# A change to a kernel

A Trainium2 kernel in Tile. Each change is traced through the code before it is run; then its result is given, and at the end why.

## The inputs

From the reference program:

~~~python
D_MODEL = 1024
BATCH = 1
SEQ = 512
DEPTH = 1
N_META = 16
CHUNK = 128
PAD = CHUNK - N_META
RET_HEADS = 4
RET_DK = D_MODEL // RET_HEADS
RET_DV = 2 * RET_DK
SB_HEADS = D_MODEL // 64
SB_DH = 64
D_FF = -(-8 * D_MODEL // (3 * 256)) * 256
ROPE_BASE = 10000.0
NORM_EPS = 1e-6
GN_EPS = 1e-5
PROJ_SPLIT = (
    RET_HEADS * RET_DK,
    RET_HEADS * RET_DK,
    RET_HEADS * RET_DV,
    RET_HEADS * RET_DV,
    SB_HEADS * SB_DH,
    SB_HEADS * SB_DH,
    SB_HEADS * SB_DH,
    D_MODEL,
    D_MODEL,
)
PROJ_WIDTH = sum(PROJ_SPLIT)
HEAD_DIM = 64
MIX_WIDTH = D_MODEL
W_A = MIX_WIDTH // 2
W_B = MIX_WIDTH - W_A
N_HEADS_A = W_A // HEAD_DIM
N_HEADS_B = W_B // HEAD_DIM
CONV_A_WIDTH = 3
CONV_B_WIDTH = 31
IN_PROJ_WIDTH = 3 * W_A + 2 * W_B
D_FF_2 = ((8 * D_MODEL // 3 + 255) // 256) * 256
RMS_EPS = 1e-6
LN_EPS = 1e-5
_drawn_inputs = setup_inputs
def setup_inputs(seed=0):
    out = dict(first_inputs(seed))
    for name, value in second_inputs(seed + 1).items():
        if name != "x":
            out[name + "_2"] = value
    return out
def setup_inputs(seed=0):
    import zlib
    import numpy as np
    out = dict(_drawn_inputs(seed))
    spreads = {}
    factors = {'norm_mix_post': 2.669,
     'norm_ffn_pre': 2.716,
     'norm_ffn_post': 12.965,
     'conv_b_bias_2': 43.416,
     'ln_b_gain_2': 155.24,
     'ln_b_bias_2': 200.0,
     'pre_mix_norm_2': 4.566,
     'post_mix_norm_2': 15.38,
     'pre_ffn_norm_2': 3.675,
     'post_ffn_norm_2': 17.784,
     'meta_tokens_2': 2.678}
    for name, (base, spread) in spreads.items():
        noise = np.random.default_rng([zlib.crc32(name.encode()), seed]).standard_normal(out[name].shape)
        drawn = base * np.exp(spread * noise) if base else spread * noise
        out[name] = __import__('jax').numpy.asarray(drawn.astype(out[name].dtype))
    for name, factor in factors.items():
        out[name] = (out[name] * factor).astype(out[name].dtype)
    return out
~~~

## The kernel

This version passes the check below. Parts that the changes do not touch are left out, as marked.

~~~python
from contextlib import ExitStack
import numpy as np
import concourse.bass as bass
import concourse.tile as tile
from concourse import mybir
from concourse.masks import make_identity
F32 = mybir.dt.float32
F32R = mybir.dt.float32r
BF16 = mybir.dt.bfloat16
AF = mybir.ActivationFunctionType
ALU = mybir.AluOpType
PSUM = bass.MemoryType.PSUM
D = 1024
T = 512
NM = 16
L = T + NM
H_R = 4
# ... lines 18 to 23 stand in the diff
    return ("B", name, r0, nk, c0, ncol)
def _feat(name, c0):
# ... lines 26 to 37 stand in the diff
        if m < 8:
            p.append(_feat("w_in", GB + 128 * m))
    for h in range(H_R):
        for base in (RQ, RK):
            for d in range(2):
                p.append(_feat("w_in", base + 256 * h + 128 * d))
        if h > 0:
            for mm in range(4):
                p.append(("R", "w_ret_out", 512 * (h - 1), mm))
        for base in (RV, RG):
            for b in range(2):
                for kk in range(2):
                    p.append(_blk("w_in", 512 * kk, 4, base + 512 * h + 256 * b, 256))
    for mm in range(4):
        p += [_feat("w_in", GA + 256 * mm), _feat("w_in", GA + 256 * mm + 128)]
        p.append(("R", "w_ret_out", 512 * (H_R - 1), mm))
    for k in range(8):
        p.append(_blk("w_out", 128 * k, 1, 0, 1024))
    for f in range(FT):
        p.append(_feat("w_ffn_in", 128 * f))
        p.append(_feat("w_ffn_in", 2816 + 128 * f))
    for hf in range(2):
        for kk in range(11):
            p.append(_blk("w_ffn_out", 256 * kk, 2, 512 * hf, 512))
    for i in range(4):
        p.append(_feat("w_in_2", 1536 + 128 * i))
        p.append(_feat("w_in_2", 2048 + 128 * i))
    for i in range(4):
        p.append(_feat("w_in_2", 512 + 128 * i))
        p.append(_feat("w_in_2", 1024 + 128 * i))
        p.append(_feat("w_in_2", 128 * i))
    for k in range(8):
        p.append(_blk("w_out_2", 128 * k, 1, 0, 1024))
    for f in range(FT):
        p.append(_feat("w_gate_2", 128 * f))
        p.append(_feat("w_up_2", 128 * f))
    for hf in range(2):
        for kk in range(11):
            p.append(_blk("w_down_2", 256 * kk, 2, 512 * hf, 512))
    return p
def pack_weights(inputs, plan):
    out = np.empty((len(plan), 128, 1024), np.float32)
    for i, s in enumerate(plan):
        w = inputs[s[1]][0]
        if s[0] == "B":
            _, _, r0, nk, c0, ncol = s
            a = w[r0:r0 + 128 * nk, c0:c0 + ncol].reshape(nk, 128, ncol).transpose(1, 0, 2)
        else:
            _, _, r0, mm = s
            a = w[r0:r0 + 512, 256 * mm:256 * mm + 256].reshape(4, 128, 2, 128).transpose(1, 2, 0, 3)
        out[i] = a.reshape(128, 1024)
    return out
def shape_constants():
    half = D // H_R // 2
    inv = np.float32(10000.0) ** (-np.arange(half, dtype=np.float32) / np.float32(half))
    ang = (np.arange(L, dtype=np.float32)[None, :] * inv.astype(np.float32)[:, None]).astype(np.float32)
    rot = np.stack([np.cos(ang.astype(np.float64)), np.sin(ang.astype(np.float64))], 1).astype(np.float32)
# ... lines 95 to 99 left out
    s = np.arange(NM)[None, :, None]
    decm = np.exp(log_g * (t + NM - s)) * scale
    mask = np.where(np.arange(128)[None, :] >= np.arange(128)[:, None], -1e30, 0.0)
    return rot, dec.astype(np.float32), decm.astype(np.float32), mask.astype(np.float32)
class Order:
    def __init__(self):
        self.now, self.n, self.tasks = 0.0, 0, []
        self.clock, self.ready = {}, {}
    def op(self, engine, cost, outs, ins):
# ... lines 109 to 115 stand in the diff
        self.now += self.left(*tiles)
    def spawn(self, gen, delay=0.0):
        t = [self.now + delay, self.n, gen, False]
        self.n += 1
        self.tasks.append(t)
        return t
    def later(self, delay, fn):
        def gen():
            fn()
            return
            yield
        return self.spawn(gen(), delay)
    def _next(self):
        return min((t for t in self.tasks), key=lambda t: (t[0], t[1]), default=None)
    def tick(self):
        while True:
            t = self._next()
            if t is None or t[0] > self.now:
                return
            self._advance(t)
    def _advance(self, t):
        try:
            d = next(t[2])
            t[0] = self.now + max(d, 1.0)
# ... lines 140 to 142 left out
    def until(self, cond):
        while not cond():
            t = self._next()
            self.now = max(self.now, t[0])
            self._advance(t)
    def done(self, t):
        self.until(lambda: t[3])
class Engine:
    def __init__(self, engine, order, name):
        self.engine, self.order, self.name = engine, order, name
    def cost(self, op, out, ins, kw):
        n = 1
# ... lines 155 to 161 stand in the diff
        if self.name == "pool":
            return 470.0 if op == "tensor_tensor" else 60.0 + 0.5 * n
        sb = [x for x in ins if x.tensor.space != PSUM]
        m = max([n] + [int(np.prod(x.shape[1:])) for x in ins])
        if op in ("tensor_copy", "tensor_scalar") and len(sb) == len(ins):
            return 70.0 + 0.52 * m
        return 70.0 + 1.04 * m + (60.0 if op == "scalar_tensor_tensor" and len(sb) == len(ins) else 0.0)
    def __getattr__(self, op):
        f = getattr(self.engine, op)
# ... lines 171 to 178 left out
class Stream:
    def __init__(self, sync, act, vec, order, raw, pool_hi, pool_lo, src, plan, load_ahead):
        self.sync, self.act, self.vec, self.order, self.raw, self.pools, self.src, self.plan = sync, act, vec, order, raw, (pool_hi, pool_lo), src, plan
        self.load_ahead = load_ahead
        self.n_raw = self.n_split = self.n_got = 0
        self.raws, self.parts, self.place = {}, {}, {}
    def load(self, upto):
        while self.n_raw < min(upto, len(self.plan)):
            t = self.raw.tile([128, 1024], F32, tag="wr", name="wr")
            self.sync.dma_start(out=t, in_=self.src[self.n_raw])
            self.raws[self.n_raw] = t
            self.n_raw += 1
    def split(self, upto, wait=True):
        while self.n_split < min(upto, len(self.plan)):
            self.load(self.n_split + 1)
            n = self.n_split
            raw = self.raws.pop(n)
            pools = self.place.get(n, self.pools)
            hi = pools[0].tile([128, 1024], F32R, tag="wh", name="wh")
            lo = pools[1].tile([128, 1024], F32R, tag="wl", name="wl")
            self.act.activation(hi, raw, AF.Copy)
            def low(hi=hi, lo=lo, raw=raw):
                self.vec.tensor_tensor(lo, raw, hi.bitcast(F32), op=ALU.subtract)
            if wait:
                low()
            self.parts[n] = (hi, lo, None if wait else self.order.later(self.order.left(hi) - 100.0, low))
            self.n_split += 1
    def ahead(self, n):
        self.split(self.n_got + n, wait=False)
    def get(self, spec, ahead=2):
        assert self.plan[self.n_got] == spec, (self.plan[self.n_got], spec)
        self.split(self.n_got + 1)
        hi, lo, t = self.parts.pop(self.n_got)
        if t and not t[3]:
            self.order.tasks.remove(t)
            next(t[2], None)
            t[3] = True
        self.split(self.n_got + 1 + ahead, wait=False)
        self.load(self.n_split + self.load_ahead)
        self.n_got += 1
        self.order.need(hi)
        return hi, lo
def body(tc, io, plan):
    nc = tc.nc
    with ExitStack() as ctx:
        pers = ctx.enter_context(tc.tile_pool(name="pers", bufs=1))
        rawp = ctx.enter_context(tc.tile_pool(name="rawp", bufs=3))
        whp = ctx.enter_context(tc.tile_pool(name="whp", bufs=4))
        wlp = ctx.enter_context(tc.tile_pool(name="wlp", bufs=4))
        gpool = ctx.enter_context(tc.tile_pool(name="gpool", bufs=2))
        stat = ctx.enter_context(tc.tile_pool(name="stat", bufs=8))
        ctx.enter_context(tc.manual_schedule())
        od = Order()
        act, vec, pool, sync = (Engine(x, od, n) for x, n in (
            (nc.scalar, "act"), (nc.vector, "vec"), (nc.gpsimd, "pool"), (nc.sync, "dma")))
        ws = Stream(sync, act, vec, od, rawp, whp, wlp, io["w"], plan, 2)
        A = slice(None)
        def cs(c0, n):
# ... lines 237 to 243 stand in the diff
        def mm3(out, a, b, start, stop):
            mm(out, a[0], b[0], start, False)
            mm(out, a[0], b[1], False, False)
# ... lines 247 to 252 stand in the diff
        def split(hi, lo, src):
            act.activation(hi, src, AF.Copy)
            vec.tensor_tensor(lo, src, hi.bitcast(F32), op=ALU.subtract)
        def load_g(i):
            g = gpool.tile([128, 1024], F32, tag="g", name="g")
            sync.dma_start(out=g, in_=io["g"][i])
            return g
        def small(tag, n=1):
            return stat.tile([128, n], F32, tag=tag, name=tag)
        def rstd_var(v, P=128):
            r = small("rstd")
            pool.tensor_tensor(r[:P], v, mhalf[:P], op=ALU.pow)
            return r[:P]
        def rstd(ssq, n, eps, P=128):
            v = small("var")
            vec.tensor_scalar(v[:P], ssq, 1.0 / n, eps, op0=ALU.mult, op1=ALU.add)
            return rstd_var(v[:P], P)
        def add_ss(a, b, P=128):
            s = small("ssum")
            vec.tensor_tensor(s[:P], a, b, op=ALU.add)
            return s[:P]
        def to_hT(hn, P, col0, pspool, tag, extra=None):
            for hf in range(2):
                ps = pspool.tile([128, 512], F32, tag=tag, name="ps_t")
                v = ps.rearrange("p (k t) -> p k t", k=4)[:, :, 0:P]
                for k in range(4):
                    transpose(v[:, k, :], hn[:P, cs(512 * hf + 128 * k, 128)])
                ks = cs(4 * hf, 4)
                hi, lo = hT_hi[:, ks, cs(col0, P)], hT_lo[:, ks, cs(col0, P)]
                split(hi, lo, v)
                if extra is not None:
                    vec.tensor_copy(extra[:, ks, 0:P], hi.bitcast(F32))
                    vec.tensor_copy(extra[:, ks, 32:32 + P], lo.bitcast(F32))
        def pre_norm(x, P, g, col0, work, pspool, tag="t", extra=None):
            hn = work.tile([128, 1024], F32, tag="hn", name="hn", bufs=2)
            ss = []
            for hf in range(2):
                s = small("ssq%d" % hf)
                act.activation(hn[:P, cs(512 * hf, 512)], x[:, cs(512 * hf, 512)], AF.Square, accum_out=s[:P])
                ss.append(s[:P])
            r = rstd(add_ss(ss[0], ss[1], P), 1024, 1e-6, P)
            yield od.left(r) - 300.0
            for hf in range(2):
                c = cs(512 * hf, 512)
                vec.scalar_tensor_tensor(hn[:P, c], x[:, c], r, g[:P, c], op0=ALU.mult, op1=ALU.mult)
            yield od.left(hn) - 600.0
            to_hT(hn, P, col0, pspool, tag, extra)
# ... lines 300 to 304 left out
        def finish(c, first, src, t, g, dst, then):
# ... lines 306 to 309 left out
            yield od.left(r) - 300.0
            for i, p in enumerate((first[0], t)):
                d = dst[:, cs(512 * i, 512)]
                vec.scalar_tensor_tensor(d, p, r, d, op0=ALU.mult, op1=ALU.add)
            yield from then(c)
        def featT(w, outs, act, nk=8):
            wv = [x.rearrange("p (k c) -> p k c", c=128) for x in w]
            for ps, c0, n in outs:
                for k in range(nk):
                    od.tick()
                    mm3(ps, pr(wv, A, k, A), pr(act, A, k, cs(c0, n)), k == 0, k == nk - 1)
        def xfeat(spec, P, act=None, act0=NM):
            w = ws.get(spec)
            ps = P.tile([128, 512], F32, tag="mm", name="ps_x")
            featT(w, [(ps, act0, T)], act or hT)
            return ps
        def lfeat(spec, P):
            w = ws.get(spec)
            ps = [P.tile([128, 512], F32, tag="mm", name="ps_l") for _ in range(2)]
            featT(w, [(ps[0][:, 0:HALF], 0, HALF), (ps[1][:, 0:HALF], HALF, HALF)], hT)
            return [x[:, 0:HALF] for x in ps]
        def zeroed(tp, shape, n):
            ts = [tp.tile(shape, F32R, name="st%d" % i, tag="st%d_%d" % (i, shape[1])) for i in range(n)]
            for t in ts:
                pool.memset(t.bitcast(F32), 0.0)
            return ts
        def stack(t, hi2, lo, src):
# ... lines 337 to 356 stand in the diff
                    wk = pr(w[k // 4], A, k % 4, A)
                    if k:
                        mm(ps[0:16, 0:256], mst[:, k, 0:16], wk[1], False, False)
                    mm(ps[0:48, 0:256], mst[:, k, :], wk[0], k == 0, k == 7)
                    if not k:
                        mm(ps[0:16, 0:256], mst[:, k, 0:16], wk[1], False, False)
                ma = mwork.tile([16, 256], F32, tag="ma", name="ma")
                act.activation(ma, ps[32:48, 0:256], AF.Copy)
                mb = mwork.tile([16, 256], F32, tag="mb", name="mb")
                vec.tensor_tensor(mb, ma, ps[0:16, 0:256], op=ALU.add)
                emit_m(mb)
        mixer1 = ExitStack()
        mwork = mixer1.enter_context(tc.tile_pool(name="mwork", bufs=1))
        mst = mixer1.enter_context(tc.tile_pool(name="mstp", bufs=1)).tile([128, 8, 48], F32R, name="mst")
# ... lines 371 to 380 stand in the diff
        ident = pers.tile([128, 128], F32, name="ident")
        make_identity(nc, ident)
        mhalf = pers.tile([128, 1], F32, name="mhalf")
        pool.memset(mhalf, -0.5)
        pool.memset(mst.bitcast(F32), 0.0)
        hT_hi = pers.tile([128, 8, L], F32R, name="hT_hi")
        hT_lo = pers.tile([128, 8, L], F32R, name="hT_lo")
        hT = (hT_hi, hT_lo)
        ysb_stack = ExitStack()
        ysb, sgb, sgp = [], {}, []
        def open_ysb():
            p = ysb_stack.enter_context(tc.tile_pool(name="ysbp", bufs=1, side="right"))
            ysb.extend([p.tile([128, 8, 512], F32R, name="ysb_hi"), p.tile([128, 8, 512], F32R, name="ysb_lo")])
            sgp.append(ysb_stack.enter_context(tc.tile_pool(name="sgp", bufs=4, side="right")))
        def gate_b(m, pool):
            ps = xfeat(_feat("w_in", GB + 128 * m), pool)
            sgb[m] = sgp[0].tile([128, 512], F32, tag="sgb", name="sgb")
# ... lines 398 to 424 stand in the diff
                rows = cs(64 * hh, 64)
                W = NM + 128 * (i + 1)
                be = S.tile([128, L], F32, tag="be", name="be", bufs=4)
                om = S.tile([128, L + 2], F32, tag="om", name="om", bufs=2)
                for a0, a1 in ([(0, W)] if W <= 512 else [(HALF, L), (0, HALF)]):
                    z = PZ.tile([128, 512], F32, tag="z", name="z")
                    zz = z[:, 0:a1 - a0]
                    mm(zz, q[hh][:, cs(128 * i, 128)], k[hh][:, a0:a1], True, False)
                    if a1 == W:
                        mm(z[:, W - 128 - a0:W - a0], identb, maskb, False, False)
                    mm(zz, q[hh][rows, cs(128 * i, 128)], klo[rows, a0:a1], False, True)
# ... lines 436 to 442 left out
            def stage_b(hd, i, be):
                if i == 0:
                    st["aT"] = [S.tile([128, 1920], F32R, tag=n, name=n) for n in ("aT_hi", "aT_lo")]
                    st["tm"] = P.tile([128, 512], F32, tag="tm", name="tm")
                aT, tm = st["aT"], st["tm"]
                tr = P.tile([128, 512], F32, tag="tr", name="tr")
                for j in range(i + 1):
                    transpose(tr[:, cs(128 * j, 128)], be[:, cs(NM + 128 * j, 128)])
                transpose(tm[0:16, cs(128 * i, 128)], be[:, 0:NM])
                n = i + 1
                d = [x[:, 128 * i:128 * i + 384 * n].rearrange("p (j c) -> p j c", c=384)[:, :, 0:128] for x in aT]
                split(d[0], d[1], tr[:, 0:128 * n].rearrange("p (j c) -> p j c", c=128))
                if i == 3:
                    stack(aMs[hd % 2], 32, 64, tm[0:16, :])
# ... lines 457 to 472 stand in the diff
                y2 = st["y2"]
                act.activation(y2[rows], av[64:128], AF.Copy)
                vec.tensor_tensor(y2[rows], y2[rows], av[0:64], op=ALU.add)
                if hh == 1:
                    split(ysb[0][:, p], ysb[1][:, p], y2)
                st["heads"] = hd + 1
            def stick(spacing):
                units = [(hd, i) for hd in range(16) for i in range(4)]
                na, nb, started, bes = 0, 0, -1e9, {}
                free = {"z": 0.0, "tr": 0.0, "av": 0.0}
                heads = []
                while st["heads"] < 16:
                    if heads and od.left(*heads[0][1:]) == 0.0 and free["av"] <= od.now:
                        hd, aT = heads[0][0], heads.pop(0)[1:3]
                        stage_c(hd, aT)
                        free["av"] = od.clock["vec"] + 100.0
                    elif nb < na and od.left(bes[nb]) == 0.0 and free["tr"] <= od.now and len(heads) < 2:
# ... lines 490 to 492 left out
                        if i == 3:
                            heads.append((hd, st["aT"][0], st["aT"][1], aMs[hd % 2]))
                        nb += 1
                    elif (na < len(units) and na - nb < 4 and units[na][0] // 2 in qkv and started + spacing <= od.now
                          and free["z"] <= od.now):
                        started = od.now
                        bes[na] = stage_a(*units[na])
                        free["z"] = od.clock["act"] + 100.0
                        na += 1
                    yield 150.0
            maskf = SC.tile([128, 128], F32, name="maskf")
            sync.dma_start(out=maskf, in_=io["mask"])
            maskb = SC.tile([128, 128], BF16, name="maskb")
            vec.tensor_copy(maskb, maskf)
# ... lines 507 to 524 stand in the diff
                    act.activation(q[n][a], ps[a], AF.Copy)
                    vec.tensor_tensor(q[n][b], ps[a], q[n][a].bitcast(F32), op=ALU.subtract)
                k = [S.tile([128, L], F32R, tag="sk%d" % n, name="sk") for n in range(2)]
                klo = S.tile([128, L], F32R, tag="sklo", name="sklo")
                for i, ps in enumerate(lfeat(_feat("w_in", SK + 128 * p), P2)):
                    for n in range(2):
                        a, b, c = cs(64 * n, 64), cs(64 - 64 * n, 64), cs(HALF * i, HALF)
                        act.activation(k[n][a, c], ps[a], AF.Copy)
# ... lines 533 to 540 stand in the diff
        macc = mixer1.enter_context(tc.tile_pool(name="macc", bufs=1))
        msb = macc.tile([128, 8, 512], F32, name="msb")
        with tc.tile_pool(name="BP", bufs=4, space=PSUM) as BP:
            for m in range(8):
                ps = xfeat(_feat("w_sb_out", 128 * m), BP, act=ysb, act0=0)
                vec.tensor_tensor(msb[:, m], sgb.pop(m), ps, op=ALU.mult)
                if m < 4:
# ... lines 548 to 557 left out
        rot = R.tile([128, 2, L], F32, name="rot")
        sync.dma_start(out=rot, in_=io["rot"])
        cos, sin = rot[:, 0], rot[:, 1]
        rvm, sM = zeroed(R, [80, 512], 2)
        off = [0, 512, 896, 1152]
        def rotate(ps1, ps2, dst, c0, s0, n):
# ... lines 564 to 569 left out
            act.activation(dst[0][:, 0, cs(s0, n)], ts[0], AF.Copy)
            vec.tensor_tensor(ts[2], ts[2], ts[3], op=ALU.add)
            act.activation(dst[0][:, 1, cs(s0, n)], ts[2], AF.Copy)
# ... lines 573 to 575 left out
        def scores(q, k, sT, dec, decm):
            for j in (0, 1, 2, 3, -1):
                t0, r = max(j, 0) * 128, (16 if j < 0 else 128)
                k0 = 0 if j < 0 else NM + 128 * j
                n = T - t0
                ps = R2.tile([128, 512], F32, tag="s", name="ps_s")
                for d in range(2):
                    mm3(ps[0:r, 0:n], pr(k, A, d, cs(k0, r)), pr(q, A, d, slice(t0, T)), d == 0, d == 1)
                tA = R.tile([128, 512], F32, tag="tA", name="ts", bufs=6)
                vec.tensor_tensor(tA[0:r, 0:n], ps[0:r, 0:n], (decm if j < 0 else dec)[0:r, 0:n], op=ALU.mult)
                if j < 0:
                    stack(sM, 32, 64, tA[0:16])
                else:
                    split(sT[0][:, cs(off[j], n)], sT[1][:, cs(off[j], n)], tA[:, 0:n])
                yield max(2500.0, od.left(ps))
        def outputs(sT, v, y):
            for i in range(4):
                ps = R2.tile([128, 512], F32, tag="y", name="ps_y", bufs=2)
                for j in range(i + 1):
                    mm3(ps, pr(sT, A, cs(off[j] + 128 * (i - j), 128)), pr(v, A, j, A), j == 0, False)
                mm(ps, sM[:, cs(128 * i, 128)], rvm, False, True)
# ... lines 597 to 601 left out
                yield od.left(r)
                vec.tensor_scalar(y[:, i], ps, mv[:, 0:1], r, op0=ALU.subtract, op1=ALU.mult)
                yield 300.0
        def turn(y):
            for c in range(4):
# ... lines 607 to 609 left out
                split(yT[0][:, :, cs(128 * c, 128)], yT[1][:, :, cs(128 * c, 128)],
                      ps.rearrange("p (e t) -> p e t", e=4))
                yield max(1500.0, od.left(yT[1]))
        def ret_out(h, mm_, then):
            w = [x.rearrange("p (m k c) -> p m k c", m=2, k=4) for x in ws.get(("R", "w_ret_out", 512 * h, mm_))]
            for m2 in range(2):
                ps = RP.tile([128, 512], F32, tag="mm", name="ps_r")
                for e in range(4):
                    od.tick()
                    mm3(ps, pr(w, A, m2, e, A), pr(yT, A, e, A), e == 0, e == 3)
                then(2 * mm_ + m2, ps)
        def ret_first(m, ps):
            act.activation(ret[:, m], ps, AF.Copy)
# ... lines 623 to 625 left out
        for h in range(H_R):
            dec = R.tile([128, T], F32, tag="dec", name="dec")
            sync.dma_start(out=dec, in_=io["dec"][h])
            decm = R.tile([16, T], F32, tag="decm", name="decm")
            sync.dma_start(out=decm, in_=io["decm"][h])
            q = [R.tile([128, 2, T], F32R, tag="qk", name="rq", bufs=4) for _ in range(2)]
            k = [R.tile([128, 2, L], F32R, tag="qk", name="rk", bufs=4) for _ in range(2)]
            ps1 = xfeat(_feat("w_in", RQ + 256 * h), RP)
            ps2 = xfeat(_feat("w_in", RQ + 256 * h + 128), RP)
            rotate(ps1, ps2, q, NM, 0, T)
            ps1 = lfeat(_feat("w_in", RK + 256 * h), RP)
            ps2 = lfeat(_feat("w_in", RK + 256 * h + 128), RP)
            for i in range(2):
                rotate(ps1[i], ps2[i], k, HALF * i, HALF * i, HALF)
            if h > 0:
                od.done(turned)
# ... lines 642 to 645 left out
            scored = od.spawn(scores(q, k, sT, dec, decm), od.left(k[1]))
            for b in range(2):
                bs = cs(256 * b, 256)
                nat_block(RV + 512 * h + 256 * b,
                          lambda c, ps: split(v[0][:, c, bs], v[1][:, c, bs], ps),
                          lambda m: stack(rvm[:, bs], 64, 32, m), RP)
            od.done(scored)
            y = R.tile([128, 4, 512], F32, tag="y", name="y")
            made = od.spawn(outputs(sT, v, y), od.left(sT[1], sM, v[1]))
# ... lines 655 to 665 left out
            for b in range(2):
                bs = cs(256 * b, 256)
                nat_block(RG + 512 * h + 256 * b, emit_g, None, RP)
                if b == 0:
                    od.done(made)
                    for f in gates:
                        f()
            turned = od.spawn(turn(y), od.left(y))
        def gate_a(m):
            ps = xfeat(_feat("w_in", GA + 128 * m), RP)
# ... lines 676 to 678 left out
        od.done(turned)
# ... lines 680 to 686 left out
        for c in range(4):
            sync.dma_start(out=h_res[:, c], in_=io["x"][128 * c:128 * c + 128])
        def ret_last(m, ps):
# ... lines 690 to 693 left out
            split(mT[0][:, m], mT[1][:, m], t)
# ... lines 695 to 702 left out
        P = ctx.enter_context(tc.tile_pool(name="P", bufs=6, space=PSUM))
# ... lines 704 to 706 left out
        def settle():
            while late:
                od.done(late.pop(0))
            while closers:
                closers.pop(0)()
        def run_tiles(tiles, first, between={}):
            def prep(n):
                spec, wide, post = tiles[n]
                w = ws.get(spec, min(2, 3 - n) if n < first else 2)
                if wide:
                    ps = [P.tile([128, 512], F32, tag="mm", name="ps")[:, 0:HALF] for _ in range(2)]
                    return w, ps, [(ps[0], 0, HALF), (ps[1], HALF, HALF)]
                ps = P.tile([128, 512], F32, tag="mm", name="ps")
                return w, ps, [(ps[:, 0:256], NM, 256), (ps[:, 256:512], NM + 256, 256)]
            while len(late) > 2:
                od.done(late.pop(0))
# ... lines 723 to 727 left out
            for n in range(first):
                featT(st[n][0], st[n][2][1:2], hT)
                tiles[n][2](st[n][1])
                ws.ahead(min(n + 1, 2))
            for n in range(first, len(tiles)):
# ... lines 733 to 735 left out
                if not tiles[n][1]:
                    outs = [(ps, NM, T)]
                featT(w, outs, hT)
                tiles[n][2](ps)
        def norm_next(g):
            def then(c):
                yield from pre_norm(h_res[:, c], 128, g, NM + 128 * c, NW, PT)
            return then
        def out_proj(name, act, gi_post, gi_pre, first, ready=None, before=None):
            gpost, gpre = load_g(gi_post), load_g(gi_pre)
            kept = 4 if ready else ws.n_split - ws.n_got
            with tc.tile_pool(name="OW", bufs=8 - kept) as OW:
                for k in range(kept, 8):
                    ws.place[ws.n_got + k] = (OW, OW)
                w, ps, pn, done = [], {}, {}, {}
                k1 = 4 if ready else 8
                def open_ps(c):
                    for hf in range(2):
                        ps[c, hf] = P.tile([128, 512], F32, tag="mm", name="ps_o")
                def step(c, hf, k):
                    od.tick()
                    mm3(ps[c, hf], pr(act, A, k, cs(128 * c, 128)), pr(w[k], A, cs(512 * hf, 512)), k == 0, k == 7)
                def close(c, hf):
                    if hf == 0:
                        pn[c] = NW.tile([128, 1024], F32, tag="pn", name="pn")
                        done[c] = half(ps[c, 0], gpost, pn[c][:, 0:512])
                    else:
                        late.append(od.spawn(finish(c, done[c], ps[c, 1], pn[c][:, 512:1024], gpost, h_res[:, c],
# ... lines 764 to 767 left out
                for k in range(k1):
                    w.append(ws.get(_blk(name, 128 * k, 1, 0, 1024), 1))
                    if before:
                        before(k)
                    for c in range(first):
                        step(c, 0, k), step(c, 1, k)
                for k in range(k1, 8):
                    w.append(ws.get(_blk(name, 128 * k, 1, 0, 1024), 4 - kept if k == 7 else 1))
                for c in range(4):
                    if ready:
                        ready(c)
# ... lines 779 to 782 left out
                    elif c >= first:
                        open_ps(c)
                    for hf in range(2):
                        for k in range(0 if c >= first and not ready else k1, 8):
                            step(c, hf, k)
                        close(c, hf)
                    if ready and c == 2:
                        ws.ahead(2)
# ... lines 791 to 797 stand in the diff
                if "fi" not in hold:
                    hold["fi"] = fi.enter_context(tc.tile_pool(name="FI", bufs=4, side="right"))
                return hold["fi"].tile([128, 512], F32, tag="ff", name="ff")
            def on_a(f):
                def post(ps):
                    sa = ftile()
                    act.activation(sa, ps, AF.Silu)
                    hold[f] = sa
                return post
            def on_b(f):
                def post(ps):
                    gt = ftile()
                    vec.tensor_tensor(gt, hold.pop(f), ps, op=ALU.mult)
                    act.activation(gT[0][:, f], gt, AF.Copy)
                    od.later(1300.0, lambda: vec.tensor_tensor(gT[1][:, f], gt, gT[0][:, f].bitcast(F32), op=ALU.subtract))
                return post
            tiles = []
            for f in range(FT):
# ... lines 816 to 819 left out
            then = then()
            f0 = []
            for hf in range(2):
                ps = [P.tile([128, 512], F32, tag="mm", name="ps_o") for _ in range(4)]
                end = 11 - (tail if hf else 0)
                def step(c, kk, w):
                    for k2 in range(2):
                        od.tick()
                        k = 2 * kk + k2
                        mm3(ps[c], pr(gT, A, k, cs(128 * c, 128)), pr(w, A, cs(512 * k2, 512)), k == 0, k == 21)
                for kk in range(end):
                    w = ws.get(_blk(names[2], 256 * kk, 2, 512 * hf, 512), 2 if kk < end - 1 else 1)
                    for c in range(4):
                        step(c, kk, w)
                w = [ws.get(_blk(names[2], 256 * kk, 2, 512 * hf, 512), 1) for kk in range(end, 11)]
                for c in range(4):
                    for kk in range(end, 11):
                        step(c, kk, w[kk - end])
                    if hf == 0:
                        f0.append(half(ps[c], gpost, ftile()))
                    else:
                        pn = NW.tile([128, 1024], F32, tag="pn", name="pn")
                        late.append(od.spawn(finish(c, f0[c], ps[c], pn[:, 0:512], gpost, h_res[:, c], then)))
# ... lines 843 to 847 left out
        def to_block2():
            g = load_g(4)
            xm = NW.tile([128, 1024], F32, tag="pn", name="xm")
            sync.dma_start(out=xm[:NM], in_=io["meta2"])
            od.spawn(pre_norm(xm[:NM], NM, g, 0, NW, PT), 20000.0)
            return norm_next(g)
        ffn((lambda f: _feat("w_ffn_in", 128 * f), lambda f: _feat("w_ffn_in", 2816 + 128 * f), "w_ffn_out"), 3, to_block2)
# ... lines 855 to 860 left out
        sync.dma_start(out=cp, in_=io["cp"])
        gpad = M.tile([128, 4, 14 + L], F32, name="gpad")
# ... lines 863 to 878 left out
        def conv_chain(i):
            js = [j for j in range(31) if j not in on_pe.get(i, ())]
            chains[i] = [(lambda j=j, n=n: conv_tap(i, j, i not in on_pe and n == 0)) for n, j in enumerate(js[:-halved])]
# ... lines 882 to 884 left out
        def conv_b():
            last = None
            parts = [chains] + ends
            while conv["part"] < 3:
                while od.clock["vec"] < od.now + 800.0 and conv["part"] < 3:
                    now = parts[conv["part"]]
                    c = [i for i in now if i != last] or list(now)
# ... lines 892 to 894 left out
                    elif c:
                        i = max(c, key=lambda i: len(now[i]))
                        now[i].pop(0)()
                        last = i
                        if not now[i]:
                            del now[i]
                    else:
                        break
                    if not now and not conv["open"]:
                        conv["part"] += 1
                yield 100.0
        def diagonals():
            DG = dg.enter_context(tc.tile_pool(name="DG", bufs=1, side="right"))
            for i, js in on_pe.items():
                gh[i] = [DG.tile([128, 14 + L], F32R, name=n, tag=n + str(i)) for n in ("g_hi", "g_lo")]
                diag[i] = [DG.tile([128, len(js), 128], F32R, name=n, tag=n + str(i)) for n in ("dg_hi", "dg_lo")]
            for i, js in on_pe.items():
                wt = [DG.tile([128, 31], F32R, name=n, tag=n + str(i)) for n in ("wt_hi", "wt_lo")]
                act.activation(wt[0], cp[:, i, 3:34], AF.Copy)
                vec.tensor_tensor(wt[1], cp[:, i, 3:34], wt[0].bitcast(F32), op=ALU.subtract)
                for n, j in enumerate(js):
                    for d, w in zip(diag[i], wt):
                        act.activation(d[:, n], ident, AF.Copy, scale=w[:, j:j + 1].bitcast(F32))
                    yield 600.0
        def conv_pe(i):
            def run():
                ps = P.tile([128, 512], F32, tag="mm", name="ps_c")
# ... lines 922 to 1005 left out
        tiles = []
# ... lines 1007 to 1040 left out
def kernel(**inputs):
# ... lines 1042 to 1058 left out
    io = {k[3:]: nc.dram_tensor(k, a.shape, mybir.dt.from_np(a.dtype), kind="ExternalInput").ap() for k, a in arrays.items()}
    io["out"] = nc.dram_tensor("out_0_dram", (T, D), F32, kind="ExternalOutput").ap()
# ... lines 1061 to 1064 left out
~~~

## The check

Each version is built for the chip and then run in the instruction-level simulator with its race detector on. The run must end, and the outputs must be finite and agree with the reference within bounds. A version can fail by a data race, a semaphore race, a deadlock, NaN or inf, wrong values, a read of memory that it has not written, or a refusal by the build. The simulator fills memory that was never written with NaN and refuses most reads of bytes that still belong to an earlier tile. Tile gives a tile its slot at its first write; tiles of one tag take their slots in the order in which the code first writes them, while other ready work may be reordered; a deadlock over slots is found when the kernel is built. The race detector takes semaphore waits and drains, with what follows from them, as order. Queue order serves between TensorE's matmuls and transposes, except in the row-tile case below; on another engine it does not order a compute instruction's write after an earlier compute instruction's read, whatever the distance. It also counts as data races, when nothing orders them, two engines on one PSUM bank and 32-partition quadrant, reads included; two matmuls from different row tiles of one tiling mode into one bank and quadrant; and two Pool instructions in which different Q7 cores both read or both write the same 16 partitions, the cores being counted from each operand's start partition. A wait on an engine's compute instruction covers its earlier compute instructions. Most reads of SBUF or PSUM bytes last written under another tensor's name are refused, padding included.

## Change 1, to the kernel above

~~~diff
--- before.py
+++ after.py
@@ -18,6 +18,7 @@
 FT = 22
 HALF = L // 2
 RQ, RK, RV, RG, SQ, SK, SV, GA, GB = 0, 1024, 2048, 4096, 6144, 7168, 8192, 9216, 10240
+PARTWISE = ("hT_", "Y_", "mT_", "yT_", "ysb_", "gg_", "z_", "v_", "st0", "st1", "hn")
 G_NAMES = ["norm_mix_pre", "norm_mix_post", "norm_ffn_pre", "norm_ffn_post",
            "pre_mix_norm_2", "post_mix_norm_2", "pre_ffn_norm_2", "post_ffn_norm_2"]
 def _blk(name, r0, nk, c0, ncol):
@@ -26,12 +27,13 @@
     return _blk(name, 0, 8, c0, 128)
 def make_plan():
     p = []
-    for q in range(4):
-        for kk in range(2):
-            p.append(_blk("w_in", 512 * kk, 4, SV + 256 * q, 256))
-        for pr in (2 * q, 2 * q + 1):
-            p.append(_feat("w_in", SQ + 128 * pr))
-            p.append(_feat("w_in", SK + 128 * pr))
+    for kk in range(2):
+        p.append(_blk("w_in", 512 * kk, 4, SV, 256))
+    for pr in range(8):
+        if 1 <= pr < 7:
+            p.append(_feat("w_in", SV + 128 * (pr + 1)))
+        p.append(_feat("w_in", SQ + 128 * pr))
+        p.append(_feat("w_in", SK + 128 * pr))
     for m in range(12):
         if m >= 4:
             p.append(_feat("w_sb_out", 128 * (m - 4)))
@@ -109,7 +111,7 @@
         t = max([self.clock.get(engine, 0.0)] + [self.ready.get(x.tensor.name, 0.0) + 130.0 for x in ins]) + cost
         self.clock[engine] = t
         for x in outs:
-            self.ready[x.tensor.name] = t
+            self.ready[x.tensor.name] = t + (2200.0 if engine == "dma" else 0.0)
     def left(self, *tiles):
         return max(0.0, max(self.ready.get(x.tensor.name, 0.0) for x in tiles) + 100.0 - self.now)
     def need(self, *tiles):
@@ -155,7 +157,7 @@
         for d in out.shape[1:]:
             n *= d
         if self.name == "dma":
-            return 500.0 + n * out.shape[0] * 4 / 380.0
+            return n * out.shape[0] * 4 / 380.0
         if self.name == "act":
             extra = sum(100.0 for k in ("accum_out", "scale", "bias") if hasattr(kw.get(k), "tensor"))
             return 60.0 + 0.9 * n + extra
@@ -237,7 +239,12 @@
             return slice(c0, c0 + n)
         def pr(x, *idx):
             return (x[0][idx], x[1][idx])
+        def stall(*xs):
+            for x in xs:
+                if not x.tensor.name.startswith(PARTWISE):
+                    od.now = max(od.now, od.ready.get(x.tensor.name, 0.0) + 100.0)
         def mm(out, a, b, start, stop):
+            stall(a, b)
             nc.tensor.matmul(out, lhsT=a, rhs=b, start=start, stop=stop)
             od.now += max(107.0, out.shape[-1] / 2.38)
             od.ready[out.tensor.name] = od.now
@@ -247,6 +254,7 @@
             mm(out, a[1], b[0], False, stop)
         def transpose(out, x):
             p = x.shape[0]
+            stall(x)
             nc.tensor.transpose(out, x, ident[:p, :p])
             od.now += 107.0
             od.ready[out.tensor.name] = od.now
@@ -337,20 +345,22 @@
             act.activation(t[0:16], src, AF.Copy)
             act.activation(t[hi2:hi2 + 16], src, AF.Copy)
             vec.tensor_tensor(t[lo:lo + 16], src, t[0:16].bitcast(F32), op=ALU.subtract)
-        def nat_block(base, emit_x, emit_m, P, then=None):
+        def nat_block(base, emit_x, emit_m, P, before=None, ahead=2):
             w = []
             for kk in range(2):
-                c = ws.get(_blk("w_in", 512 * kk, 4, base, 256))
+                c = ws.get(_blk("w_in", 512 * kk, 4, base, 256), ahead)
                 w.append([x.rearrange("p (k c) -> p k c", c=256) for x in c])
             for c in range(4):
+                if before:
+                    before(c)
                 ps = P.tile([128, 512], F32, tag="mm", name="ps_n")
                 for k in range(8):
                     od.tick()
                     mm3(ps[:, 0:256], pr(hT, A, k, cs(NM + 128 * c, 128)), pr(w[k // 4], A, k % 4, A), k == 0, k == 7)
-                if then:
-                    then(c)
                 emit_x(c, ps[:, 0:256])
             if emit_m is not None:
+                if before:
+                    before(4)
                 ps = P.tile([128, 512], F32, tag="mm", name="ps_m")
                 for k in range(8):
                     od.tick()
@@ -371,10 +381,12 @@
         front = ExitStack()
         F = front.enter_context(tc.tile_pool(name="F", bufs=1, side="right"))
         x0 = [F.tile([128, 1024], F32, tag="xin%d" % c, name="xin") for c in range(5)]
-        sync.dma_start(out=x0[0], in_=io["x"][0:128])
+        for hf in range(2):
+            sync.dma_start(out=x0[0][:, cs(512 * hf, 512)], in_=io["x"][0:128, cs(512 * hf, 512)])
         g = load_g(0)
+        ws.load(1)
+        sync.dma_start(out=x0[1], in_=io["x"][128:256])
         ws.load(2)
-        sync.dma_start(out=x0[1], in_=io["x"][128:256])
         sync.dma_start(out=x0[2], in_=io["x"][256:384])
         sync.dma_start(out=x0[3], in_=io["x"][384:512])
         sync.dma_start(out=x0[4][:NM], in_=io["meta"])
@@ -398,27 +410,25 @@
             act.activation(sgb[m], ps, AF.Sigmoid)
         with tc.tile_pool(name="S", bufs=2) as S, tc.tile_pool(name="SC", bufs=1) as SC, \
                 tc.tile_pool(name="SP", bufs=1, space=PSUM) as P, tc.tile_pool(name="SZ", bufs=2, space=PSUM) as PZ, tc.tile_pool(name="SP2", bufs=3, space=PSUM) as P2:
-            vms, aMs = zeroed(SC, [80, 256], 2), zeroed(SC, [80, 512], 2)
+            vms, aMs = zeroed(SC, [80, 128], 4), zeroed(SC, [80, 512], 2)
             qkv, st = {}, {"heads": 0}
-            norms = []
+            norms, there = [], {}
+            def first_norm(c):
+                P_ = 128 if c < 4 else NM
+                yield from pre_norm(x0[c][:P_], P_, g, NM + 128 * c if c < 4 else 0, F, PZ, "z", extra=mst if c == 4 else None)
+                there[c] = od.ready[hT_lo.tensor.name] + 100.0
             for c in range(5):
-                P_ = 128 if c < 4 else NM
-                norms.append(pre_norm(x0[c][:P_], P_, g, NM + 128 * c if c < 4 else 0, F, PZ, "z", extra=mst if c == 4 else None))
-            def rest(n):
-                for _ in norms[n]:
-                    pass
+                norms.append(od.spawn(first_norm(c), od.left(x0[c])))
+            for n in range(2):
+                od.later(od.left(ws.raws[n]), lambda n=n: ws.split(n + 1, False))
             def first_norms(c):
-                rest(c + 1)
-                if c < 3:
-                    next(norms[c + 2])
-                else:
+                od.done(norms[c])
+                od.now = max(od.now, there[c])
+                if c == 4:
                     front.close()
                     open_ysb()
-            next(norms[0])
-            ws.split(1)
-            rest(0)
-            ws.split(2)
-            next(norms[1])
+                    ws.ahead(2)
+            od.until(lambda: ws.n_split == 2)
             def stage_a(hd, i):
                 p, hh = hd // 2, hd % 2
                 q, k, klo, _, _ = qkv[p]
@@ -457,16 +467,15 @@
             def stage_c(hd, aT):
                 p, hh = hd // 2, hd % 2
                 _, _, _, v, vm = qkv[p]
-                vh = 2 * (p % 2) + hh
                 rows = cs(64 * hh, 64)
                 av = P.tile([128, 512], F32, tag="av", name="av")
                 def high(j):
-                    mm(av[:, 128 * j:], v[:, j, vh].rearrange("p a e -> p (a e)"), aT[0][:, 512 * j:384 * j + 512],
+                    mm(av[:, 128 * j:], v[:, j, hh].rearrange("p a e -> p (a e)"), aT[0][:, 512 * j:384 * j + 512],
                        j == 0, j == 3)
                 def low(j):
-                    mm(av[0:64, 128 * j:], v[:, j, vh, 0], aT[1][:, 512 * j:384 * j + 512], False, False)
+                    mm(av[0:64, 128 * j:], v[:, j, hh, 0], aT[1][:, 512 * j:384 * j + 512], False, False)
                 high(0), low(0), high(1), low(1), high(2), low(2), low(3)
-                mm(av[0:64], vm[:, cs(64 * vh, 64)], aMs[hh], False, False)
+                mm(av[0:64], vm[:, cs(64 * hh, 64)], aMs[hh], False, False)
                 high(3)
                 if hh == 0:
                     st["y2"] = S.tile([128, T], F32, tag="y2", name="y2", bufs=1)
@@ -507,18 +516,40 @@
             identb = SC.tile([128, 128], BF16, name="identb")
             vec.tensor_copy(identb, ident)
             stick_task = od.spawn(stick(2100.0))
-            v = vm = None
+            vs = {}
+            def v_tile(p):
+                vs[p] = S.tile([128, 4, 2, 2, 64], F32R, tag="v", name="v", bufs=3), vms[p % 4]
+                return vs[p]
+            def turn_v(p, vT):
+                v, vm = v_tile(p)
+                ps = P2.tile([128, 512], F32, tag="mm", name="ps_v")
+                for j in range(4):
+                    transpose(ps[:, cs(128 * j, 128)], vT[:, cs(NM + 128 * j, 128)])
+                split(v[:, :, :, 0, :], v[:, :, :, 1, :], ps.rearrange("p (j h e) -> p j h e", j=4, h=2))
+                ps = P2.tile([128, 512], F32, tag="mm", name="ps_v")
+                transpose(ps[0:NM, 0:128], vT[:, 0:NM])
+                stack(vm, 64, 32, ps[0:NM, 0:128])
             for p in range(8):
                 if p >= 2:
                     od.until(lambda: st["heads"] >= 2 * (p - 1))
-                if p % 2 == 0:
-                    v = S.tile([128, 4, 4, 2, 64], F32R, tag="v", name="v")
-                    vm = vms[p // 2 % 2]
-                    def emit_x(c, ps, v=v):
-                        s = ps.rearrange("p (h e) -> p h e", h=4)
-                        split(v[:, c, :, 0, :], v[:, c, :, 1, :], s)
-                    nat_block(SV + 128 * p, emit_x, lambda m: stack(vm, 64, 32, m), P2, None if p else first_norms)
+                if p == 0:
+                    v_tile(0), v_tile(1)
+                    def emit_x(c, ps):
+                        for n in range(2):
+                            s = ps[:, cs(128 * n, 128)].rearrange("p (h e) -> p h e", h=2)
+                            split(vs[n][0][:, c, :, 0, :], vs[n][0][:, c, :, 1, :], s)
+                    def emit_m(m):
+                        for n in range(2):
+                            stack(vs[n][1], 64, 32, m[:, cs(128 * n, 128)])
+                    nat_block(SV, emit_x, emit_m, P2, first_norms, 0)
+                elif p < 7:
+                    vT = S.tile([128, L], F32, tag="vT", name="vT", bufs=1)
+                    for i, ps in enumerate(lfeat(_feat("w_in", SV + 128 * (p + 1)), P2)):
+                        act.activation(vT[:, cs(HALF * i, HALF)], ps, AF.Copy)
+                    turning = od.later(od.left(vT), lambda p=p, vT=vT: turn_v(p + 1, vT))
                 ps = xfeat(_feat("w_in", SQ + 128 * p), P2)
+                if 1 <= p < 7:
+                    od.done(turning)
                 q = [S.tile([128, T], F32R, tag="sq%d" % n, name="sq") for n in range(2)]
                 for n in range(2):
                     a, b = cs(64 * n, 64), cs(64 - 64 * n, 64)
@@ -533,8 +564,7 @@
                         vec.tensor_tensor(klo[a, c], ps[a], k[n][a, c].bitcast(F32), op=ALU.subtract)
                 for n in range(2):
                     vec.tensor_copy(k[n][cs(64 - 64 * n, 64)], k[n][cs(64 * n, 64)].bitcast(F32))
-                od.later(od.left(q[0], q[1], k[0], k[1], klo, v, vm),
-                         lambda p=p, x=(q, k, klo, v, vm): qkv.__setitem__(p, x))
+                od.later(od.left(q[0], q[1], k[0], k[1], klo), lambda p=p, x=(q, k, klo) + vs[p]: qkv.__setitem__(p, x))
             for m in range(4):
                 gate_b(m, P2)
             od.done(stick_task)
@@ -791,7 +821,7 @@
         def ffn(names, gi_post, then, tail=3):
             G = ExitStack()
             gp = G.enter_context(tc.tile_pool(name="G", bufs=1))
-            gT = (gp.tile([128, FT, 512], F32R, name="g_hi"), gp.tile([128, FT, 512], F32R, name="g_lo"))
+            gT = (gp.tile([128, FT, 512], F32R, name="gg_hi"), gp.tile([128, FT, 512], F32R, name="gg_lo"))
             fi = ExitStack()
             hold = {}
             def ftile():
~~~

### Trace

1. The diff, in order.
 - `PARTWISE`: a tuple of name prefixes, read only by the emission clock.
 - `make_plan`: SV becomes one 256-wide block pair, then `_feat` tiles for pr 1 to 6.
 - `Order.op` and the dma cost: 2200 is added to readiness and the fixed 500 is dropped.
 - `stall`: moves `od.now` before matmuls and transposes.
 - `nat_block`: `then` becomes `before`, called ahead of each tile, plus an `ahead` count.
 - Front loads: x0[0] goes in two halves; w0 comes before x0[1], w1 after.
 - `vms`: four [80,128] tiles. The norms become five spawned tasks, using F tags `hn` (bufs=2) and PZ tag `z`.
 - `stage_c`: index `vh` becomes `hh`.
 - `v`: [128,4,2,2,64], bufs=3; `vT` bufs=1; `turn_v` uses P2 tag `mm`.
 - `qkv` publishing drops v and vm from its delay; `gT` is renamed.

2. Does the plan match the gets? The plan has SV blocks kk=0,1, then for pr=0 SQ, SK; for pr=1 SV+256, SQ+128, SK+128; for pr=6 SV+896, SQ, SK; for pr=7 SQ, SK. The loop does `nat_block(SV, ...)` at p=0, `SV + 128 * (p + 1)` for p 1 to 6, then SQ and SK. They agree, so the assert in `get` holds.

3. Are the v operands sound? At p=1, `turn_v(2, vT)` transposes vT columns 16+128j into `ps[:, 128j]`, giving [tokens, 128 features] = 2 heads of 64. `v[:, :, :, 0, :]` has steps 256, 128, 1; `v[:, j, hh]` is 128 contiguous columns, as `high` needs. The two `lfeat` halves of 264 fill all 528 columns of vT, and its transposes are F32 against the F32 `ident`. Legal.

4. Does the v rotation hold? v0, v1 and v2 take three slots. v3 is written at p=2, after `st["heads"] >= 2`, so heads 0 and 1 have been issued. v4 reuses v1 at p=3 after heads 4. `vms[4 % 4]` is rewritten there too, after its heads. `od.done(turning)` emits the turn before the pair is published, and vT has its readers emitted before the next p. `stack(vm, 64, 32, ...)` writes rows 0:16, 64:80, 32:48; the gaps keep the zeros of `zeroed`. Closed.

5. PSUM: tm, tr, av are 3 banks, z 2, mm 3: eight, as before. The vector subtraction in `split` reads one PSUM and one SBUF operand.

6. Now the norms. Removed: `rest(c + 1)` followed by `next(norms[c + 2])`, which finished an earlier norm before starting another, so at most two `hn` tiles were open. Added: `norms.append(od.spawn(first_norm(c), od.left(x0[c])))` for all five. `pre_norm` takes `hn = work.tile(..., tag="hn", name="hn", bufs=2)`. Can three be open at once?

7. Start times, with dma cost n·P·4/380. A [128,1024] tile costs 1380. The clock reads, the first load starting at 130 from `Order.op`'s input term: x0[0] 1510, g 2889, w0 4269, x0[1] 5649, w1 7029, x0[2] 8408, x0[3] 9788, x0[4] 9960 (16 rows, 172). With 2200 for readiness and 100 in `left`, the tasks start at about 3810, 7949, 10708, 12088 and 12260.

8. First trip, norm 0 at 3810: two Squares on act at about 621 each, then `add_ss`, `tensor_scalar`, and the 470 pool pow put r near 6083. It yields to 5883, emits two `scalar_tensor_tensor`, yields to about 7038, then emits its transposes. It ends before norm 1 starts. Slot A is free for a later tile.

9. Middle trip, norm 2, starting at 10708 or when `od.now` next reaches it. Norm 1's second Square ends near 9879, and the w1 split of 982 follows on act, to about 10861. Norm 2's Squares then end near 11482 and 12103, and r comes near 13000 or later, because `maskb` and the second `low` also load the vec clock. Its first resume is therefore past 12600. Norms 3 and 4 are due at 12088 and 12260. `_next` takes the smallest time, so both are advanced before norm 2 resumes. A larger `od.now` does not change this: `t[0] = self.now + max(d, 1.0)` only pushes norm 2 further back.

10. Does anything hold norm 4 back? The wait `od.until(lambda: ws.n_split == 2)` ends near 9329, and `first_norms(c)` waits only for norm c. Neither `od.tick()` nor `od.done` limits the number of started tasks. So when norm 4 runs to its first `yield`, the hn tiles of norms 2 and 3 are both open, with their `scalar_tensor_tensor` and transposes not yet emitted. Two slots, three tiles.

11. Is this only a delay or a cycle? Norm 4 emits `act.activation(hn[:P, ...], ..., AF.Square, ...)`, its first write of hn, which must wait for a slot. A slot is released after the transposes of norm 2 (or norm 3) read hn, and these need that norm's `scalar_tensor_tensor` on vec. But norm 4 emits `add_ss`, a vec op that reads its Squares' sums, before its yield, hence ahead of norm 2's and norm 3's `scalar_tensor_tensor`. The Trainium skill's PSUM page states that ScalarE and VectorE queues are strict FIFO. With emission order kept by `tc.manual_schedule()`: act Square of 4 waits for PE transposes of 2, these wait for vec scaling of 2, that sits behind vec `add_ss` of 4, which waits for act Square of 4. A cycle.

12. Could the other slot free it? If norm 1 is still unfinished when norm 3 starts, norm 3 waits for norm 1's transposes; norm 1's scaling is already ahead on vec, so that one resolves. Norm 4's alternative slot belongs to norm 3, whose scaling is likewise behind `add_ss` of 4. No slot helps.

13. Could the names change the picture? If all `xin` shared one readiness entry, the five would start together and the third would block in the same way.

14. Remaining places. `front.close()` at c=4 follows all norms. `nat_block(..., 0)` delays extra splits until `ws.ahead(2)`. The two half loads of x0[0] write disjoint columns. The `gT` rename moves both tiles with all their uses.

15. Weighing: v rotation, shapes and banks close. The uncapped norm tasks put a third `hn` into two slots with a FIFO cycle through act, vec and PE, on the printed costs. What remains uncertain is whether the builder keeps emission order exactly. The forecast is a deadlock over slots, reported at build.

Verdict before the run: it deadlocks (chance of passing: 13 in 100).

### Result

The version deadlocked.

~~~text
DeadlockException: Deadlock detected!
Tile wr_462 (needed by I-463, InstDMACopy from kernel.py::179) is waiting for a slot of tag 'wr' (without tag= or offset=, a tile's tag is its name) of pool 'rawp' (bufs=3); all of that tag's slots are held by wr_192, wr_194, wr_457.
Tile hn_237 (needed by I-239, InstActivation from kernel.py::179) is waiting for a slot of tag 'hn' (without tag= or offset=, a tile's tag is its name) of pool 'F' (bufs=2); all of that tag's slots are held by hn_198, hn_223.
If the tiles on a line above must be live at the same time, raise bufs= for their tag or give some of them another tag.
  line 1091, in kernel: with tile.TileContext(nc) as tc:
~~~

## Trying a fix

Steps 10 and 11 found it: hn_237, for activation I-239, is a third `hn` while hn_198 and hn_223 hold both slots of pool `F`. The message does not say whose norm each is. The `wr_462` line likely follows, the splits being stuck too. Five spawned norms need five slots, in `F` only.

~~~diff
--- before.py
+++ after.py
@@ -292,6 +292,6 @@
                     vec.tensor_copy(extra[:, ks, 0:P], hi.bitcast(F32))
                     vec.tensor_copy(extra[:, ks, 32:32 + P], lo.bitcast(F32))
-        def pre_norm(x, P, g, col0, work, pspool, tag="t", extra=None):
-            hn = work.tile([128, 1024], F32, tag="hn", name="hn", bufs=2)
+        def pre_norm(x, P, g, col0, work, pspool, tag="t", extra=None, bufs=2):
+            hn = work.tile([128, 1024], F32, tag="hn", name="hn", bufs=bufs)
             ss = []
             for hf in range(2):
@@ -416,5 +416,5 @@
             def first_norm(c):
                 P_ = 128 if c < 4 else NM
-                yield from pre_norm(x0[c][:P_], P_, g, NM + 128 * c if c < 4 else 0, F, PZ, "z", extra=mst if c == 4 else None)
+                yield from pre_norm(x0[c][:P_], P_, g, NM + 128 * c if c < 4 else 0, F, PZ, "z", extra=mst if c == 4 else None, bufs=5)
                 there[c] = od.ready[hT_lo.tensor.name] + 100.0
             for c in range(5):
~~~

With five slots no front norm's Square waits for another norm's transposes, so the cycle through ScalarE, VectorE and TensorE cannot form. Pool `F` grows to 20 + 20 = 40 KiB per partition, exactly what `ysb` (32 KiB) and `sgp` (8 KiB) take on the same side afterwards, so space should hold. Pool `NW` keeps two slots. The main risk is a later slot cycle or race in the new v path or the shifted tasks that this deadlock hid. Chance of passing: 76 in 100.

The patched version passed the check.

The run confirms that five `hn` slots clear the deadlock and that pool `F` fits; it was not run on a chip. The patch cures the fault, adds no order and keeps the spawned norms. It gives up 12 KiB per partition in `F` until `front.close()`. "Five spawned norms need five slots" is too strong: by steps 8 and 9 norm 0 ends before norm 1 starts, so five is an upper bound.

## Why change 1 failed

The deciding rule comes from the deadlock message: a tag has `bufs` slots, and a further tile waits until one is released. Before the change `rest(c + 1)` ran before `next(norms[c + 2])`, so at most one norm stood at its first `yield`, and two slots were enough. That the circle closes relies on `tc.manual_schedule()` keeping emission order, which the deadlock supports.

On a chip. The build stops while the instructions are being ordered, so no program exists and nothing reaches a chip.

The trace in hindsight. The forecast was right. Steps 10 and 11 decided it, with the slot count and the circle through act, vec and the transposes.

The times in steps 7 to 9 are estimates from `od` costs, and the message does not identify the norms by number, so that norm 4 is the one that blocks stays unconfirmed. The trace did not foresee the `wr` line; it went away with the `hn` count alone, which bears out that it was a consequence. The patched version, which changes only that count, settles that the v rotation, plan and PSUM steps hide no failure of this check.

To carry over. When generators that ran in a fixed interleaving become independently spawned tasks, count how many can stand at any `yield` holding a tile, and compare that with the tag's `bufs`. A count above `bufs` is only a wait where the holder's remaining work can still run, as in step 12 for norm 1; it is a deadlock where that work is queued behind work that needs the waiting tile.
